# A change to a kernel

A Trainium2 kernel in raw Bass. Each change is traced through the code before it is run; then its result is given, and at the end why.

## The inputs

From the reference program:

~~~python
D_MODEL = 1024
BATCH = 1
SEQ = 512
DEPTH = 2
SSM_WIDTH = D_MODEL // 2
SSM_GROUP = 16
SSM_GROUPS = SSM_WIDTH // SSM_GROUP
SSM_STATE = 64
POOL_WIDTH = D_MODEL // 2
POOL_WINDOWS = (2, 4, 8, 16)
POOL_GROUP = POOL_WIDTH // len(POOL_WINDOWS)
HEAD_DIM = 64
N_HEADS = (D_MODEL // 2) // HEAD_DIM
N_KV_HEADS = 2
GQA_GROUP = N_HEADS // N_KV_HEADS
ATTN_WIDTH = N_HEADS * HEAD_DIM
KV_WIDTH = N_KV_HEADS * HEAD_DIM
BRANCH_WIDTH = D_MODEL // 2
N_BRANCH = 3
CMP_BLOCK = 32
CMP_STRIDE = 16
CMP_HIDDEN = 256
SEL_BLOCK = 64
SEL_TOP = 16
WINDOW = 512
Q_BLOCK = 64
ROPE_THETA = 10000.0
FF_HIDDEN = -(-8 * D_MODEL // (3 * 256)) * 256
DEEPNORM_ALPHA = (2 * DEPTH) ** 0.25
DEEPNORM_BETA = (8 * DEPTH) ** -0.25
LN_EPS = 1e-5
NEG = -1e30
IN_SIZES = (SSM_WIDTH, POOL_WIDTH, ATTN_WIDTH) + (KV_WIDTH,) * 6 + (3 * N_HEADS, N_BRANCH * D_MODEL)
IN_WIDTH = sum(IN_SIZES)
IN_OFFSETS = tuple(sum(IN_SIZES[:i + 1]) for i in range(len(IN_SIZES) - 1))
~~~

The reference program's inputs, by name, type and shape:

~~~text
x: float32 [1, 512, 1024]
positions: int32 [1, 512]
w_in: float32 [2, 1024, 5400]
ssm_a_re: float32 [2, 32, 64]
ssm_a_im: float32 [2, 32, 64]
ssm_log_dt: float32 [2, 32]
ssm_b_re: float32 [2, 32, 64, 16]
ssm_b_im: float32 [2, 32, 64, 16]
ssm_c_re: float32 [2, 32, 16, 64]
ssm_c_im: float32 [2, 32, 16, 64]
ssm_d: float32 [2, 512]
ssm_w_glu: float32 [2, 512, 1024]
pool_w: float32 [2, 4, 128, 128]
pool_scale: float32 [2, 512]
cmp_pos: float32 [2, 2, 32, 64]
cmp_w1: float32 [2, 2, 2048, 256]
cmp_b1: float32 [2, 2, 256]
cmp_w2: float32 [2, 2, 256, 64]
w_branch: float32 [2, 3, 512, 1024]
w_out: float32 [2, 1024, 1024]
ln_g: float32 [2, 2, 1024]
ln_b: float32 [2, 2, 1024]
ffn_w_in: float32 [2, 1024, 5632]
ffn_w_out: float32 [2, 2816, 1024]
~~~

## The kernel

This version passes the check below. Parts that the changes do not touch are left out, as marked.

~~~python
import math
from contextlib import ExitStack
import numpy as np
import concourse.bass as bass
from concourse import mybir
D, S, L, P = 1024, 512, 2, 128
KD = D // P
FF = 2816
KF = FF // P
HD, CH, NCMP, CSTR = 64, 256, 31, 16
NP = 32
SG, SC, SN = 32, 16, 64
# ... lines 13 to 31 left out
OC = OGL + NGL
OO = OC + 2 * NC
OF = OO + NO
OG = OF + NF
NSLAB = OG + NG
ACT_OUTS = OGL
DGL, DC, DF = 0, 8, 40
# ... lines 39 to 53 left out
def build_program(nc, wstream, w1s, smalls, norms, consts, xin, pos, out):
# ... lines 55 to 59 left out
    ADD, SUB, MUL, MAX, MIN = ALU.add, ALU.subtract, ALU.mult, ALU.max, ALU.min
# ... lines 61 to 64 left out
    used = {}
    def place(name, at, shape, dt=f32):
        n = 1
        for d in shape[1:]:
            n *= d
        used[name] = (at, at + n)
        return nc.alloc_sbuf_tensor_at(name, shape, dt, offset=base + 4 * at)
# ... lines 72 to 84 left out
    raw = own("raw", [P, 2, 1024])
    whi = own("whi", [P, 2, 1024], f32r)
    wlo = own("wlo", [P, 2, 1024], f32r)
    big_at = top[0]
# ... lines 89 to 92 left out
    xt = place("xt", xf_at, [P, 4, D])
# ... lines 94 to 101 left out
    ys_at = top[0]
# ... lines 103 to 108 left out
    kv_at = top[0]
# ... lines 110 to 117 left out
    gq = own("gq", [P, 4, 24])
# ... lines 119 to 123 left out
    at = big_at + 8192 + 10 * S
# ... lines 125 to 144 left out
    at = big_at + 4096
# ... lines 146 to 150 left out
    at = xf_at
# ... lines 152 to 156 left out
    at = big_at + 8192
# ... lines 158 to 170 left out
    at = ys_at
# ... lines 172 to 179 left out
    rt1 = place("rt1", big_at + 20480 + 512, [P, S])
    rt2 = place("rt2", big_at + 20480 + 1024, [P, S])
    at = big_at + 12288
# ... lines 183 to 188 left out
    qraw_a = place("qraw_a", big_at + 11776, [P, S])
    qsh_a = place("qsh_a", big_at + 3584, [P, S])
    pc_a = place("pc_a", big_at + 10880, [P, 4, 2, NP])
    qraws = (qraw_a, qraw_b)
    qhi = place("qhi", big_at + 19200, [P, S], f32r)
    qlo = place("qlo", big_at + 19712, [P, S], f32r)
    krh = place("krh", used["sm"][0] + SM["bre"][0], [P, 2, S], f32r)
    krl = place("krl", used["kro"][0], [P, 2, S], f32r)
    qt1 = place("qt1", used["toep"][0] + S, [P, S])
    assert at <= big_at + 20480
    pla = place("pla", xf_at, [P, 4, S])
    plb = place("plb", xf_at + 2048, [P, 4, S])
    gt = place("gt", kv_at, [P, S])
    gv = place("gv", kv_at + 512, [P, S])
# ... lines 203 to 212 stand in the diff
    ctx = ExitStack()
    with ctx:
# ... lines 215 to 220 stand in the diff
        x_in = [sem("x_in_%d" % g) for g in range(4)]
        x_hi, x_ready = sem("x_hi"), sem("x_ready")
        consts_in, small_head_in, small_in = sem("consts_in"), sem("small_head_in"), sem("small_in")
        w1_in = [sem("w1_keys_in"), sem("w1_values_in")]
        rope_arg, rope_done = sem("rope_arg"), sem("rope_done")
        toep_zero = sem("toep_zero")
        qgate_psum, qgate_copied, qgate_tok, qgate_tanh = (sem(n) for n in ("qgate_psum", "qgate_copied", "qgate_tok", "qgate_tanh"))
        k_shifted, krot_done = [sem("k_rope_shifted"), sem("k_cmp_shifted")], sem("krot_done")
        vtok_psum, vtok_ready = sem("vtok_psum"), sem("vtok_ready")
        z_perm, z_ready = sem("z_perm"), sem("z_ready")
        z2_in = [sem("z2_keys_in"), sem("z2_values_in")]
        hid_tok, hid_copied, hid_psum, hid_biased, hid_ready = (
            sem(n) for n in ("hid_tok", "hid_copied", "hid_psum", "hid_biased", "hid_ready"))
        kc_psum, kc_ready = sem("kc_psum"), sem("kc_ready")
        masks_ready = sem("masks_ready")
        gelu_arg, gelu_tanh = sem("gelu_arg"), sem("gelu_tanh")
        dt_ready, angle_ready, sincos_ready = (sem(n) for n in ("dt_ready", "angle_ready", "sincos_ready"))
        lam_ready, eph_ready = (sem(n) for n in ("lam_ready", "eph_ready"))
        u_stored, u8_in = sem("u_stored"), [sem("u8_in_%d" % j) for j in range(4)]
        mats_even_ready, vt_psum, vt_ready, ka_psum, ka_copied, k_stored, k_zeroed = (
            sem(n) for n in ("mats_even_ready", "vt_psum", "vt_ready", "ka_psum", "ka_copied", "k_stored", "k_zeroed"))
        mats_ready = [mats_even_ready, sem("mats_odd_ready")]
        vmat_ready = sem("vmat_ready")
        toep_in = [sem("toep_in_even"), sem("toep_in_odd")]
        x_state_psum, x_state_taken, h_ready, y_psum, y8_ready, yt_psum, yfm_in = (sem(n) for n in ("x_state_psum", "x_state_taken", "h_ready", "y_psum", "y8_ready", "yt_psum", "yfm_in"))
        ygelu_ready, ys_hi, ys_ready = sem("ygelu_ready"), sem("ys_hi"), sem("ys_ready")
        qrot_psum, q_shifted, q_ready = sem("qrot_psum"), sem("q_shifted"), sem("q_ready")
        cs_psum, cs_taken, cs_shift, cs_exp, cs_ready, cs_tpsum, cs_tready = (
            sem(n) for n in ("cs_psum", "cs_taken", "cs_shift", "cs_exp", "cs_ready", "cs_tpsum", "cs_tready"))
        s_psum, s_max, s_exp, s_ratio, p_first, p_second, s_tpsum, pt_first, pt_second, o_psum, o_hi, o_ready = (
            sem(n) for n in ("s_psum", "s_max", "s_exp", "s_ratio", "p_first", "p_second", "s_tpsum", "pt_first", "pt_second", "o_psum", "o_hi", "o_ready"))
        pool_ready, mix_psum, mix_hi_ready, mix_ready = sem("pool_ready"), sem("mix_psum"), sem("mix_hi_ready"), sem("mix_ready")
        glu_tanh, glu_raw, glu_hi, glu_ready = sem("glu_tanh"), sem("glu_raw"), sem("glu_hi"), sem("glu_ready")
        mg_tanh, mg_raw, mg_hi, mg_ready = sem("mg_tanh"), sem("mg_raw"), sem("mg_hi"), sem("mg_ready")
        t_psum, ln_var, ln_sd, ln_scalars, ln_first, ln_second, xt_psum, ln_x = (
            sem(n) for n in ("t_psum", "ln_var", "ln_sd", "ln_scalars", "ln_first", "ln_second", "xt_psum", "ln_x"))
        ff_tanh, ff_raw, ff_hi, ff_ready = sem("ff_tanh"), sem("ff_raw"), sem("ff_hi"), sem("ff_ready")
        x_stored, x_back = sem("x_stored"), sem("x_back")
        out_done = sem("out_done")
# ... lines 260 to 265 stand in the diff
            return (4, 5, 2, 3)[c] if first else c
        def token_view(buf, half, g):
            return buf[:, 2 * half:2 * half + 2, 2 * P * g:2 * P * g + 2 * P].rearrange("p t (m j) -> p m t j", j=P)
        def block_view(buf, half, g):
            return buf[:, 2 * g:2 * g + 2, 2 * P * half:2 * P * half + 2 * P].rearrange("p m (t j) -> p m t j", j=P)
# ... lines 271 to 309 left out
        def _(sp):
            sp.dma_start(raw[:, 0, :], wstream[0, :, :]).then_inc(raw_loaded[0], 16)
            sp.wait_ge(x_hi, 2)
            sp.dma_start(raw[:, 1, :], wstream[1, :, :]).then_inc(raw_loaded[1], 16)
            with sp.Fori(0, L * NSLAB // 2 - 1) as h:
                for s in range(2):
                    sp.wait_ge(lo_ready, h * 2 + (s + 3))
                    sp.dma_start(raw[:, s, :], wstream[ds(h * 2 + (s + 2), 1), :, :].rearrange("a p n -> p (a n)"))\
                        .then_inc(raw_loaded[s], 16)
            for half in range(2):
                for g in range(4):
                    if g % 2 == 0:
                        sp.wait_ge(ln_x, (2 * L - 1) * 8 + 2 * half + g // 2 + 1)
                    else:
                        sp.wait_ge(x_ready, 2 * L * 8 + 2 * half + g // 2 + 1)
                    part = slice(2 * half, 2 * half + 2), slice(2 * P * g, 2 * P * g + 2 * P)
                    sp.dma_start(out[:, part[0], part[1]], xt[:, part[0], part[1]]).then_inc(out_done, 16)
            sp.wait_ge(out_done, 128)
        @block.gpsimd
        def _(pool):
            def wait(signal, value):
                pool.drain()
                pool.wait_ge(signal, value)
                pool.tensor_tensor(carry[:, 0:1], carry[:, 1:2], carry[:, 1:2], ADD)
# ... lines 334 to 342 left out
            wait(x_in[3], 16)
# ... lines 344 to 351 left out
            def cmul(orr, oi, ar, ai, br, bi, t1, t2):
# ... lines 353 to 355 left out
                tt(orr, t1, t2, SUB)
# ... lines 357 to 361 left out
            for l in range(L):
                if l:
                    wait(mix_ready, l * 4 + 1)
                    load_head(l)
                    load_small(l)
                def load_w1():
# ... lines 368 to 374 stand in the diff
                    for t in range(4):
                        pool.dma_start(scr_x[:, t, :], xt[:, t, :]).then_inc(x_stored, 16)
                wait(sincos_ready, l + 1)
                pool.memset(php[:, 0, 0, :], 1.0)
# ... lines 379 to 381 left out
                for w in (1, 2, 4):
                    lo, n = slice(1, w + 1), slice(w + 1, 2 * w + 1)
                    pr, pi = bc(php[:, 0, w, :], 1, w), bc(php[:, 1, w, :], 1, w)
                    cmul(php[:, 0, n, :], php[:, 1, n, :], php[:, 0, lo, :], php[:, 1, lo, :], pr, pi, lam[:, 0, lo, :], lam[:, 1, lo, :])
# ... lines 386 to 388 left out
                if l == 0:
                    wait(slab_done, 4)
# ... lines 391 to 405 left out
                def shift_q(j):
                    slab = first_slab(j - 1)
                    wait(act_out_freed, l * ACT_OUTS + 2 + (slab + 1))
# ... lines 409 to 416 left out
                for t in range(4):
                    wait(slab_done, l * NSLAB + OC + 15 + t + 3)
                    pool.dma_start(xt[:, t, :], (scr_x if l else xin)[:, t, :]).then_inc(x_back, 16)
        @block.tensor
        def _(pe):
            def products(bank, slot, blocks, hi, lo, first=True, last=True):
                for i, (blk, k) in enumerate(blocks):
                    wh = whi[:, slot, blk * P:blk * P + P]
                    wl = wlo[:, slot, blk * P:blk * P + P]
                    pe.matmul(ps[:, bank, :], wh, hi[:, k, :], start=first and i == 0, stop=False)
                    pe.matmul(ps[:, bank, :], wh, lo[:, k, :], start=False, stop=False)
                    m = pe.matmul(ps[:, bank, :], wl, hi[:, k, :], start=False, stop=last and i == len(blocks) - 1)
                return m
            def x_slab(h, c, bank, freed, o):
# ... lines 431 to 442 stand in the diff
                return m
            def residual(n, fh):
                if n % 2 == 0 and fh == 0:
                    pe.wait_ge(x_back, (n // 2 + 1) * 64)
                for t in range(4):
                    for m in range(4):
                        pe.matmul(ps[:, tile_bank(fh, t), P * m:P * m + P], xt[:, t, P * (4 * fh + m):P * (4 * fh + m) + P], ident,
                                  start=m == 0, stop=False, is_transpose=True)
            def token_products(slot, fh, t, k0, hi, lo, last):
                dst = ps[:, tile_bank(fh, t), :]
                for q in range(2):
                    a, b = hi[:, k0 + q, P * t:P * t + P], lo[:, k0 + q, P * t:P * t + P]
                    wh, wl = whi[:, slot, S * q:S * q + S], wlo[:, slot, S * q:S * q + S]
                    pe.matmul(dst, a, wh, start=False, stop=False)
                    pe.matmul(dst, a, wl, start=False, stop=False)
                    m = pe.matmul(dst, b, wh, start=False, stop=last and q == 1)
                return m
            def turn_back(n, half, rt):
                if half == 0 or n == 2 * L - 1:
                    pe.wait_ge(ln_first, n + half + 1)
                pe.wait_ge(ln_second, n * 4 + 2 + 2 * half)
                for g in range(4):
                    for m in range(2):
                        for t in range(2):
                            x = pe.transpose(ps[:, turned_bank(half, g), 2 * P * m + P * t:2 * P * m + P * t + P],
                                             rt[:, 2 * half + t, 2 * P * g + P * m:2 * P * g + P * m + P], ident)
                    x.then_inc(xt_psum, 1)
            def to_tokens(n, at, pairs, hi, lo, freed, taken, each, rt):
                for fh in range(2):
                    if fh:
                        pe.wait_ge(dve_out_freed, freed)
                    residual(n, fh)
                    for s in range(pairs - 2 * fh):
                        c = at + fh * pairs + s
                        pe.wait_ge(lo_ready, c + 3)
                        if fh == 0:
# ... lines 479 to 486 stand in the diff
                    token_products(a % 2, 1, t, k, hi, lo, False)
                pe.wait_ge(lo_ready, b + 3)
                for t in (0, 1):
                    token_products(b % 2, 1, t, k + 2, hi, lo, True).then_inc(t_psum, 1)
                for t in (2, 3):
                    m = token_products(a % 2, 1, t, k, hi, lo, False)
                m.then_inc(slab_done, 1)
                token_products(b % 2, 1, 2, k + 2, hi, lo, True).then_inc(t_psum, 1)
# ... lines 495 to 512 stand in the diff
                ao = l * ACT_OUTS
                do = l * DVE_OUTS
                first_pair(l * 2, l * NSLAB, xt)
                for i in range(2, NA1):
                    x_slab(hl_ + i // 2, i % 2, i % 2, act_out_freed, ao + (i + 1))
                pe.wait_ge(small_in, l * 16 + 16)
                wg = smv("wg", KD, 32)
                for k in range(KD):
                    m = pe.matmul(ps[32 * (k % 4):32 * (k % 4) + 32, 7, :].rearrange("p (t j) -> p t j", j=P), wg[:, k, :],
                                  xt[:, :, P * k:P * k + P], start=k < 4, stop=k >= 4)
# ... lines 523 to 529 left out
                def a2_slab(i):
                    x_slab(hl_ + (OA2 + i - i % 2) // 2, i % 2, i % 2, act_out_freed, ao + OA2 + (i + 1))
# ... lines 532 to 708 left out
                def part_slab(n, k0, k1):
                    if k0 == 0:
                        pe.wait_ge(lo_ready, l * NSLAB + (n + 3))
                        pe.wait_ge(act_out_freed, ao + (n + 2))
                    m = products(6, n % 2, [(k, k) for k in range(k0, k1)], xh, xl, k0 == 0, k1 == KD)
                    if k1 == KD:
                        m.then_inc(slab_done, 1)
# ... lines 716 to 762 left out
                with pe.Fori(0, NGL // 2) as i:
# ... lines 764 to 766 left out
                    for c in range(2):
                        pe.wait_ge(lo_ready, h * 2 + (c + 3))
                        pe.wait_ge(dve_out_freed, do + DGL + i * 4 + (2 * c + 2))
                        products(2 * c, c, four, ysh, ysl)
                        products(2 * c + 1, c, four_up, ysh, ysl).then_inc(slab_done, 1)
                pe.wait_ge(mix_ready, l * 4 + 5)
                pe.wait_ge(dve_out_freed, do + DC + 2)
                for c in range(2 * NC):
                    q, pr = c % 5, c // 5
                    first = do + DC + 8 * pr
# ... lines 777 to 780 left out
                    pe.wait_ge(lo_ready, l * NSLAB + OC + c + 3)
                    if q == 0:
                        pe.wait_ge(mg_tanh, l * 4 + pr + 1)
                    else:
                        pe.wait_ge(dve_out_freed, first + {1: 4, 4: 8}[q])
                    if c == 1:
                        pe.wait_ge(glu_ready, l * 4 + 4)
                    hi, lo = {0: (plh, pll), 1: (glh, gll), 4: (nsh, nsl)}[q]
                    products(bank, c % 2, four, hi, lo)
                    products(bank + 1, c % 2, four_up, hi, lo).then_inc(slab_done, 1)
                to_tokens(l * 2, l * NSLAB + OO, KD // 2, mgh, mgl, do + 4 + DF, mg_ready, lambda s: l * 4 + s + 1, xt)
                first_pair(l * 2 + 1, l * NSLAB + OF, xt)
                for c in (2, 3):
                    x_slab(hl_ + OF // 2, c, c, dve_out_freed, do + DF + (c + 1))
                with pe.Fori(0, NF // 4 - 1) as i:
                    for c in range(4):
                        h = hl_ + OF // 2 + 2 + i * 2
                        x_slab(h, c, c, dve_out_freed, do + DF + 4 + i * 4 + (c + 1))
                to_tokens(l * 2 + 1, l * NSLAB + OG, KF // 2, hh, hl, do + 4 + DVE_OUTS, ff_ready, lambda s: l * KF + 2 * s + 2, xt)
            turn_back(2 * L - 1, 1, xt)
        @block.scalar
        def _(act):
            def split_hi(h, c):
# ... lines 804 to 809 stand in the diff
                pair = slice(2 * half, 2 * half + 2)
                act.wait_ge(ln_var, n * 2 + half + 1)
                act.activation(lnrs[:, pair], lnrs[:, pair], ACT.Sqrt).then_inc(ln_sd, 1)
            def normalized(n, half, rt):
                act.wait_ge(ln_scalars, n * 2 + half + 1)
                for t in (2 * half, 2 * half + 1):
                    for fh in (0, 1) if half and n < 2 * L - 1 else (1,):
                        x = act.activation(rt[:, t, S * fh:S * fh + S], ps[:, tile_bank(fh, t), :], ACT.Identity,
                                           bias=lnnb[:, t:t + 1], scale=lnrs[:, t:t + 1])
                    x.then_inc(ln_second, 1)
            def gained(n, half, g, rt, last):
                if last and g % 2:
                    return
                act.wait_ge(xt_psum, n * 8 + 4 * half + g + 1)
                for m in range(2):
                    at = n % 2 * 16 + 2 * g + m
                    gain, shift = nrm[:, n // 2, at:at + 1], nrm[:, n // 2, at + 8:at + 9]
# ... lines 827 to 843 stand in the diff
            def x_part(buf, q):
                return buf[:, 2 * (q // 2):2 * (q // 2) + 2, 4 * P * (q % 2):4 * P * (q % 2) + 4 * P].rearrange("p t (m j) -> p m t j", j=P)
            def x_blocks(buf, q):
                return buf[:, 4 * (q % 2):4 * (q % 2) + 4, 2 * P * (q // 2):2 * P * (q // 2) + 2 * P].rearrange("p m (t j) -> p m t j", j=P)
            for q in range(4):
                part = slice(2 * (q // 2), 2 * (q // 2) + 2), slice(4 * P * (q % 2), 4 * P * (q % 2) + 4 * P)
                act.dma_start(xt[:, part[0], part[1]], xin[:, part[0], part[1]]).then_inc(x_in[q], 16)
            for q in range(4):
                act.wait_ge(x_in[q], 16)
                act.activation(x_blocks(xh, q), x_part(xt, q), ACT.Copy).then_inc(x_hi, 1)
                if q == 0:
                    split_hi(0, 0)
            split_hi(0, 1)
            for l in range(L):
                hl_ = l * (NSLAB // 2)
                ao = l * ACT_OUTS
# ... lines 860 to 866 stand in the diff
                    for t in range(9):
                        act.activation(rp[:, t, :], st[:, 1, :], ACT.Exp, scale=float(t))
                    act.activation(php[:, 1, 1, :], st[:, 2, :], ACT.Sin)
                    act.activation(php[:, 0, 1, :], st[:, 3, :], ACT.Sin).then_inc(sincos_ready, 1)
# ... lines 871 to 904 left out
                act.activation(gqt[:, :], ps[:, 7, :], ACT.Copy).then_inc(qgate_copied, 1)
# ... lines 906 to 948 left out
                act.activation(gq[:, :, :].rearrange("p t c -> p (t c)"), ps[:, 7, 0:96], ACT.Tanh, scale=0.5).then_inc(qgate_tanh, 1)
# ... lines 950 to 971 left out
                def y_back(b, j, bank):
                    act.wait_ge(yt_psum, b + 1)
                    act.activation(yfm[:, j, :].rearrange("p (h t n) -> p h t n", h=2, t=4),
                                   ps[:, bank, :].rearrange("p (t h n) -> p h t n", h=2, t=4), ACT.Copy).then_inc(yfm_in, 1)
                def b1_split(i):
                    split_hi(hl_ + OB1 // 2, i)
                def u_out(i, n, bank):
                    slab_out(hl_, n)
                    act.activation(upool[:, i, :], ps[:, bank, :], ACT.Copy).then_inc(act_out_freed, 1)
# ... lines 981 to 983 left out
                def query_out(j, n, bank):
                    slab_out(hl_, n)
                    act.activation(att_bufs(j)[0][:, :], ps[:, bank, :], ACT.Copy, scale=SCALE).then_inc(act_out_freed, 1)
# ... lines 987 to 1051 left out
                def heads_out(j):
                    act.wait_ge(o_psum, l * 4 + (j + 1))
                    act.activation(nsh[:, j, :], ps[:, 7, :], ACT.Copy).then_inc(o_hi, 1)
# ... lines 1055 to 1059 left out
                def mix_hi(g):
                    act.wait_ge(mix_psum, l * 4 + (g + 1))
                    act.activation(plh[:, g, :], ps[:, mix_bank(g), :], ACT.Copy, scale=smv("psc")[:, g:g + 1]).then_inc(mix_hi_ready, 1)
                for i in range(32):
# ... lines 1064 to 1067 left out
                    if u < 4:
                        act.activation(probt[:, i % 2, :, 0:w], ps[:, 2, 0:2 * w].rearrange("p (v n) -> p v n", v=2), ACT.Copy).then_inc(pt_first, 1)
                    else:
                        act.activation(probt[:, i % 2, 0, 0:w], ps[:, 2, 0:w], ACT.Copy).then_inc(pt_first, 1)
# ... lines 1072 to 1092 left out
                    if u == 2:
                        act.wait_ge(cs_tpsum, b + 1)
                        act.activation(pct[:, :], ps[0:2 * NP, 3, :], ACT.Copy).then_inc(cs_tready, 1)
# ... lines 1096 to 1106 left out
                with act.Fori(0, NGL // 2) as i:
                    h = hl_ + OGL // 2 + i
                    for c in range(2):
                        split_hi(h, c + 1)
                        slab_out(h, c)
                        act.activation(gt[:, :], ps[:, 2 * c + 1, :], ACT.Tanh, scale=0.5).then_inc(glu_tanh, 1)
                        act.wait_ge(glu_raw, l * 4 + i * 2 + (c + 1))
                        act.activation(glh[:, ds(i * 2 + c, 1), :].rearrange("p a n -> p (a n)"), gv[:, :], ACT.Copy, scale=0.5).then_inc(glu_hi, 1)
                def merged_hi(pr):
                    act.wait_ge(mg_raw, l * 4 + pr + 1)
                    act.activation(mgh[:, 2 * pr:2 * pr + 2, :], acc[:, :, :], ACT.Copy, scale=0.5 / ALPHA).then_inc(mg_hi, 1)
                for c in range(2 * NC):
                    split_hi(hl_ + OC // 2, c + 1)
                    if c % 5 == 3:
                        slab_out(hl_ + OC // 2, c)
                        act.activation(tg2[:, :, :].rearrange("p b n -> p (b n)"), ps[:, 0:2, :].rearrange("p b n -> p (b n)"), ACT.Tanh, scale=0.5)\
                           .then_inc(mg_tanh, 1)
# ... lines 1124 to 1139 stand in the diff
                            act.activation(hh[:, ds(i * 2 + c // 2, 1), :].rearrange("p a n -> p (a n)"), fb[:, c // 2, :], ACT.Copy, scale=0.5 / ALPHA)\
                               .then_inc(ff_hi, 1)
                ff_pairs(hl_ + OF // 2, 0, True)
# ... lines 1143 to 1155 stand in the diff
                return dve.tensor_tensor(o, a, b, op)
            def cmul(orr, oi, ar, ai, br, bi, t1, t2, conj=False, neg_i=False):
                tt(t1, ar, br, MUL)
                tt(t2, ai, bi, MUL)
                dve.drain()
                tt(orr, t1, t2, ADD if conj else SUB)
# ... lines 1162 to 1165 left out
                if neg_i:
                    return dve.scalar_tensor_tensor(oi, t1, -1.0, t2, MUL, SUB)
                return tt(oi, t1, t2, SUB if conj else ADD)
            def cmul4(orr, oi, ar, ai, br, bi, t, conj=False, taken=None):
# ... lines 1170 to 1176 left out
                tt(orr, t[0], t[1], ADD if conj else SUB)
                return tt(oi, t[2], t[3], SUB if conj else ADD)
# ... lines 1179 to 1193 left out
            def first_stats(done):
                dve.wait_ge(slab_done, done)
                for t in range(4):
                    dve.bn_stats(lnst[:, t, 0, :], ps[:, tile_bank(0, t), :])
            def second_stats(n, t, done):
                if t < 3:
                    dve.wait_ge(t_psum, n * 3 + t + 1)
                else:
                    dve.wait_ge(slab_done, done)
                dve.bn_stats(lnst[:, t, 1, :], ps[:, tile_bank(1, t), :])
                dve.drain()
                dve.bn_aggr(lnmv[:, t, :], lnst[:, t, :, :].rearrange("p f s -> p (f s)"))
            def variances(half):
                pair = slice(2 * half, 2 * half + 2)
                dve.drain()
                dve.tensor_scalar(lnrs[:, pair], lnmv[:, pair, 1], EPS / ALPHA ** 2, None, ADD).then_inc(ln_var, 1)
            def scalars(n, half):
                pair = slice(2 * half, 2 * half + 2)
                dve.wait_ge(ln_sd, n * 2 + half + 1)
                dve.reciprocal(lnrs[:, pair], lnrs[:, pair])
                dve.drain()
                dve.scalar_tensor_tensor(lnnb[:, pair], lnmv[:, pair, 0], -1.0, lnrs[:, pair], MUL, MUL).then_inc(ln_scalars, 1)
            def halves(n, half, g, rt, last):
                if last:
                    if g % 2:
                        dve.wait_ge(xt_psum, n * 8 + 4 * half + g + 1)
                        for m in range(2):
                            at = n % 2 * 16 + 2 * g + m
                            src = ps[:, turned_bank(half, g), 2 * P * m:2 * P * m + 2 * P].rearrange("p (t j) -> p t j", j=P)
                            x = dve.tensor_scalar(token_view(rt, half, g)[:, m, :, :], src, nrm[:, n // 2, at:at + 1], nrm[:, n // 2, at + 8:at + 9], MUL, ADD)
                        x.then_inc(x_ready, 1)
                    return
                dve.wait_ge(ln_x, n * 8 + 4 * half + g + 1)
                x, hi = token_view(rt, half, g), block_view(xh, half, g)
# ... lines 1228 to 1262 stand in the diff
            dve.memset(tiny[:, 1:2], 0.0).then_inc(slab_done, 2)
            dve.memset(tiny[:, 2:3], 0.0).then_inc(act_out_freed, 2)
            dve.memset(tiny[:, 3:4], 0.0).then_inc(dve_out_freed, 4)
            dve.memset(tiny[:, 5:6], 0.0).then_inc(o_ready, 1)
            dve.memset(tiny[:, 6:7], 0.0).then_inc(mix_ready, 1)
# ... lines 1268 to 1284 left out
            for q in range(4):
# ... lines 1286 to 1289 left out
                tt(xl[:, v[0], v[1]].rearrange(four, j=P), x, xh[:, v[0], v[1]].rearrange(four, j=P).bitcast(f32), SUB).then_inc(x_ready, 2)
# ... lines 1291 to 1293 left out
            for l in range(L):
                hl_ = l * (NSLAB // 2)
# ... lines 1296 to 1474 left out
                def query_parts(j):
# ... lines 1476 to 1479 left out
                    tt(qlo[:, :], q[:, :], qhi[:, :].bitcast(f32), SUB).then_inc(q_ready, 1)
# ... lines 1481 to 1489 left out
                def compressed_shift(j):
# ... lines 1491 to 1494 left out
                    tt(pc[:, :, :, :], pc[:, :, :, :], per_column(mc), SUB).then_inc(cs_shift, 1)
# ... lines 1496 to 1512 left out
                def scale(i):
# ... lines 1514 to 1519 left out
                    tt(rat, rat, gq[:, t, 6 * j + 1 + br:6 * j + 5 + br:3], MUL).then_inc(s_ratio, 1)
                    dve.drain()
                    dve.tensor_scalar(prob[:, i % 3, 1, 0:n], prob[:, i % 3, 1, 0:n], rat[:, 1:2], None, MUL).then_inc(p_second, 1)
                def heads_low(j):
                    dve.wait_ge(o_hi, l * 4 + (j + 1))
                    tt(nsl[:, j, :], ps[:, 7, :], nsh[:, j, :].bitcast(f32), SUB).then_inc(o_ready, 1)
# ... lines 1526 to 1536 left out
                def gelu_low(j):
                    dve.wait_ge(ys_hi, l * 4 + (j + 1))
                    dve.scalar_tensor_tensor(ysl[:, j, :].rearrange("p (n t) -> p n t", t=TAP), ygt[:, :].rearrange("p (t n) -> p n t", n=NCH), 0.5,
                                             ysh[:, j, :].rearrange("p (n t) -> p n t", t=TAP).bitcast(f32), MUL, SUB).then_inc(ys_ready, 1)
# ... lines 1541 to 1550 left out
                def pool_sums(k, g):
                    w, src, dst = 1 << k, (upool, pla, plb, pla)[k], (pla, plb, pla, plb)[k]
# ... lines 1553 to 1611 left out
                with dve.Fori(0, NGL // 2) as i:
                    h = hl_ + OGL // 2 + i
                    for c in range(2):
# ... lines 1615 to 1619 left out
                        dve.scalar_tensor_tensor(gll[:, o, :].rearrange("p a n -> p (a n)"), gv[:, :], 0.5,
                                                 glh[:, o, :].rearrange("p a n -> p (a n)").bitcast(f32), MUL, SUB).then_inc(glu_ready, 1)
# ... lines 1622 to 1627 left out
                for c in range(2 * NC):
                    h = hl_ + OC // 2
                    split_lo(h, c + 1)
                    q, pr = c % 5, c // 5
                    flat = "p b n -> p (b n)"
                    if q == 0 and pr:
                        low_parts(pr - 1)
                    if q in (0, 1):
                        dst = (acc, tmp)[q]
                        gate = 2 * pr + 8 * (1 - q)
                        dve.drain()
                        slab_out(h, c)
                        dve.scalar_tensor_tensor(dst[:, :, :].rearrange(flat), gates[:, gate:gate + 2, :].rearrange(flat), 1.0,
                                                 ps[:, 2 * q:2 * q + 2, :].rearrange(flat), ADD, MUL).then_inc(dve_out_freed, 2)
                    if q == 4:
                        slab_out(h, c)
                        dve.wait_ge(mg_tanh, l * 4 + pr + 2)
                        dve.scalar_tensor_tensor(tmp[:, :, :].rearrange(flat), tg2[:, :, :].rearrange(flat), 1.0,
                                                 ps[:, 2:4, :].rearrange(flat), ADD, MUL).then_inc(dve_out_freed, 4)
                    if q in (1, 4):
                        dve.drain()
                        x = tt(acc[:, :, :], acc[:, :, :], tmp[:, :, :], ADD)
# ... lines 1650 to 1664 stand in the diff
                            split_lo(h, c + 1)
                        p = c // 2
                        if c % 2 == 0:
                            dve.wait_ge(ff_tanh, l * KF + i * 2 + (p + 1))
# ... lines 1669 to 1675 stand in the diff
                            dve.scalar_tensor_tensor(hl[:, o, :].rearrange("p a n -> p (a n)"), fb[:, p, :], 0.5 / ALPHA,
                                                     hh[:, o, :].rearrange("p a n -> p (a n)").bitcast(f32), MUL, SUB).then_inc(ff_ready, 1)
                            dve.drain()
                            dve.memset(tiny[:, 0:1], 0.0).then_inc(dve_out_freed, 2)
# ... lines 1680 to 1687 stand in the diff
    heads = np.concatenate([np.r_[h * HD:(h + 1) * HD] for j in range(4) for h in (j, j + 4)])
    stream = np.zeros((L, NSLAB, P, 8, P), f)
    def chunks(w, cols):
        return w[:, cols].reshape(-1, P, len(cols)).transpose(1, 0, 2)
    for l in range(L):
        n = 0
        def put(*parts):
            nonlocal n
            at = 0
            for part in parts:
                stream[l, n, :, at:at + part.shape[1], :] = part
                at += part.shape[1]
            n += 1
        def cols(a):
            return np.arange(a, a + P)
        for a in (1792, 2048, 1536, 1664, 1920, 2176):
            put(chunks(w_in[l], cols(a)))
        for j in range(4):
            put(chunks(w_in[l], cols(P * j)))
# ... lines 1707 to 1724 left out
        for m in range(4):
            put(chunks(v["ssm_w_glu"][l], cols(P * m)), chunks(v["ssm_w_glu"][l], cols(512 + P * m)))
        br = [w_br[l, 0], w_br[l, 1], w_br[l, 2][heads]]
        for m in range(0, 8, 2):
            for b in (1, 0):
                put(chunks(br[b], cols(P * m)), chunks(br[b], cols(P * (m + 1))))
            for c in (0, 1):
                put(chunks(w_in[l], cols(gate0 + P * (16 + m + c))))
            put(chunks(br[2], cols(P * m)), chunks(br[2], cols(P * (m + 1))))
        def by_tokens(w):
            rows = w.reshape(-1, 2, P, 2, 4, P).transpose(3, 0, 2, 1, 4, 5)
            for half in rows:
                for pair in half:
                    put(pair.reshape(P, 8, P))
        by_tokens(v["w_out"][l])
        for i in range(KF):
            put(chunks(v["ffn_w_in"][l], cols(P * i)))
# ... lines 1742 to 1747 stand in the diff
        a, b = SM[name]
        sm[:, :, a:b] = x.reshape(L, P, b - a)
    def by_state(x):
        return np.moveaxis(x.reshape(L, GP, 2 * SN, *x.shape[3:]), 1, 2)
    fill("are", by_state(v["ssm_a_re"]))
    fill("aim", by_state(v["ssm_a_im"]))
    fill("ldt", by_state(np.broadcast_to(v["ssm_log_dt"][:, :, None], (L, SG, SN))))
# ... lines 1755 to 1758 left out
    dsk = np.zeros((L, P, SG), f)
    dsk[:, 0:SC, :] = v["ssm_d"].reshape(L, SG, SC).transpose(0, 2, 1)
    fill("dsk", dsk)
    fill("psc", v["pool_scale"].reshape(L, 4, P).transpose(0, 2, 1))
    fill("b1", v["cmp_b1"].reshape(L, 4, P).transpose(0, 2, 1))
    g24 = [2304 + b * 8 + kv * 4 + j for j in range(4) for kv in range(2) for b in range(3)]
    wg = np.zeros((L, P, KD, 32), f)
    wg[:, :, :, 0:24] = v["w_in"][:, :, g24].reshape(L, KD, P, 24).transpose(0, 2, 1, 3)
    fill("wg", wg)
    fill("wpool", v["pool_w"].transpose(0, 2, 1, 3))
    fill("w2", v["cmp_w2"].reshape(L, 4, P, HD).transpose(0, 2, 1, 3))
# ... lines 1770 to 1814 left out
~~~

## The check

Each version is built for the chip and then run in the instruction-level simulator with its race detector on. The run must end, and the outputs must be finite and agree with the reference within bounds. A version can fail by a data race, a semaphore race, a deadlock, NaN or inf, wrong values, a read of memory that it has not written, or a refusal by the build. The simulator fills memory that was never written with NaN and refuses most reads of bytes that still belong to an earlier tile.

## Change 1, to the kernel above

~~~diff
--- before.py
+++ after.py
@@ -203,10 +203,16 @@
     acc = place("acc", kv_at, [P, 2, S])
     tmp = place("tmp", kv_at + 1024, [P, 2, S])
     tg2 = place("tg2", big_at + 20480, [P, 2, S])
-    lnst = place("lnst", kv_at + 1024, [P, 4, 2, 6])
-    lnmv = place("lnmv", kv_at + 1024 + 48, [P, 4, 2])
-    lnrs = place("lnrs", kv_at + 1024 + 56, [P, 4])
-    lnnb = place("lnnb", kv_at + 1024 + 64, [P, 4])
+    gq_at = used["gq"][0]
+    lnst = place("lnst", gq_at, [P, 4, 2, 6])
+    lnmv = place("lnmv", gq_at + 48, [P, 4, 2])
+    lnrs = place("lnrs", gq_at + 56, [P, 4])
+    lnnb = place("lnnb", gq_at + 64, [P, 4])
+    next_hi, next_lo = [], []
+    for at in ([big_at + 16384 + 1024 * i for i in range(4)], [kv_at, kv_at + 1024, kv_at + 2048, ys_at + 3072]):
+        k = len(next_hi)
+        next_hi.append([place("next_hi%d%d" % (k, i), at[i], [P, 1024], f32r) for i in range(2)])
+        next_lo.append([place("next_lo%d%d" % (k, i), at[2 + i], [P, 1024], f32r) for i in range(2)])
     ft = place("ft", ys_at, [P, 2, S])
     fa = place("fa", ys_at + 1024, [P, 2, S])
     fb = place("fb", ys_at + 2048, [P, 2, S])
@@ -215,6 +221,7 @@
         ps = ctx.enter_context(nc.psum_tensor("ps", [P, 8, S], f32))
         def sem(name):
             return ctx.enter_context(nc.semaphore(name))
+        pair_done = sem("pair_done")
         raw_loaded = [sem("raw_loaded_even"), sem("raw_loaded_odd")]
         hi_ready, lo_ready, slab_done = sem("hi_ready"), sem("lo_ready"), sem("slab_done")
         act_out_freed, dve_out_freed = sem("act_out_freed"), sem("dve_out_freed")
@@ -260,6 +267,8 @@
         block = ctx.enter_context(nc.Block())
         def tile_bank(fh, t):
             return 4 + t if fh == 0 else t
+        def split_early(n):
+            return n < 2 * L - 1
         def turned_bank(half, g):
             return (4, 5, 0, 1)[g] if half == 0 else (6, 7, 2, 3)[g]
         def f_bank(first, c):
@@ -368,7 +377,7 @@
                     for j in range(2):
                         pool.dma_start(w1[:, j, :], w1s[ds(l * 2 + j, 1), :, :].rearrange("a p n -> p (a n)")).then_inc(w1_in[j], 16)
                 if l:
-                    wait(slab_done, l * NSLAB + 2)
+                    wait(slab_done, l * NSLAB + 4)
                     load_w1()
                 if l:
                     wait(ln_x, l * 16)
@@ -431,12 +440,13 @@
                 pe.wait_ge(lo_ready, h * 2 + (c + 3))
                 pe.wait_ge(freed, o)
                 products(bank, c % 2, [(k, k) for k in range(KD)], xh, xl).then_inc(slab_done, 1)
-            def x_quarter(n, half, g, x_before):
+            def x_quarter(n, c, half, g):
                 cols = slice(2 * P * half, 2 * P * half + 2 * P)
-                dst = ps[:, 4 + n % 2, cols]
-                pe.wait_ge(x_ready, x_before + 4 * half + g + 1)
+                dst = ps[:, 4 + c, cols]
+                hi, lo = (next_hi[(n - 1) % 2][c], next_lo[(n - 1) % 2][c]) if n else (whi[:, c, :], wlo[:, c, :])
+                pe.wait_ge(x_ready, n * 8 + 4 * half + g + 1)
                 for k in (2 * g, 2 * g + 1):
-                    wh, wl = whi[:, n % 2, k * P:k * P + P], wlo[:, n % 2, k * P:k * P + P]
+                    wh, wl = hi[:, k * P:k * P + P], lo[:, k * P:k * P + P]
                     pe.matmul(dst, wh, xh[:, k, cols], start=k == 0, stop=False)
                     pe.matmul(dst, wh, xl[:, k, cols], start=False, stop=False)
                     m = pe.matmul(dst, wl, xh[:, k, cols], start=False, stop=k == KD - 1)
@@ -479,8 +489,9 @@
                             pe.wait_ge(taken, each(s))
                         for t in range(4):
                             m = token_products(c % 2, fh, t, 2 * s, hi, lo, fh == 0 and s == pairs - 1)
-                        m.then_inc(slab_done, 1)
-                a, b = at + 2 * pairs - 2, at + 2 * pairs - 1
+                        m.then_inc(slab_done, 3 if split_early(n) and fh and s == pairs - 3 else 1)
+                a = at + 2 * pairs - (0 if split_early(n) else 2)
+                b = a + 1
                 k = 2 * pairs - 4
                 pe.wait_ge(lo_ready, a + 3)
                 for t in (0, 1):
@@ -495,18 +506,26 @@
                 turn_back(n, 0, rt)
                 token_products(b % 2, 1, 3, k + 2, hi, lo, True).then_inc(slab_done, 1)
             def first_pair(n, at, rt):
-                pe.wait_ge(lo_ready, at + 3)
+                if n == 0:
+                    for c in range(2):
+                        pe.wait_ge(lo_ready, c + 3)
+                        for g in range(4):
+                            x_quarter(n, c, 0, g)
+                    for c in range(2):
+                        for g in range(4):
+                            m = x_quarter(n, c, 1, g)
+                        m.then_inc(slab_done, 1)
+                    return
+                pe.wait_ge(lo_ready, at + 2)
+                for g, c in ((0, 0), (1, 0), (0, 1), (1, 1), (2, 0), (2, 1), (3, 0), (3, 1)):
+                    if (g, c) == (3, 0):
+                        turn_back(n - 1, 1, rt)
+                    x_quarter(n, c, 0, g)
                 for g in range(4):
-                    x_quarter(at, 0, g, n * 8)
-                if n:
-                    turn_back(n - 1, 1, rt)
-                pe.wait_ge(lo_ready, at + 4)
-                for g in range(4):
-                    x_quarter(at + 1, 0, g, n * 8)
-                for c in range(2):
-                    for g in range(4):
-                        m = x_quarter(at + c, 1, g, n * 8)
-                    m.then_inc(slab_done, 1)
+                    for c in range(2):
+                        m = x_quarter(n, c, 1, g)
+                        if g == 3:
+                            m.then_inc(pair_done, 1)
             ident = cnv("ident")
             for l in range(L):
                 hl_ = l * (NSLAB // 2)
@@ -804,6 +823,22 @@
                 act.wait_ge(raw_loaded[c % 2], (h + (c // 2 + 1)) * 16)
                 act.wait_ge(slab_done, h * 2 + (c + 1))
                 act.activation(whi[:, c % 2, :], raw[:, c % 2, :], ACT.Copy).then_inc(hi_ready, 1)
+            def split_hi_next(n, c, i):
+                act.wait_ge(raw_loaded[c % 2], (c // 2 + 1) * 16)
+                act.activation(next_hi[n % 2][i][:, :], raw[:, c % 2, :], ACT.Copy).then_inc(hi_ready, 1)
+            def split_hi_last(c):
+                act.wait_ge(raw_loaded[c % 2], (c // 2 + 1) * 16)
+                act.wait_ge(slab_done, c - 1)
+                act.activation(whi[:, c % 2, :], raw[:, c % 2, :], ACT.Copy).then_inc(hi_ready, 1)
+            def out_stage_split(n, at, c, pairs):
+                if not split_early(n) or c < 2 * pairs - 2:
+                    split_hi(0, at + c)
+                else:
+                    split_hi_next(n, at + c, c - (2 * pairs - 2))
+            def out_stage_last(n, at, pairs):
+                if split_early(n):
+                    split_hi_last(at + 2 * pairs)
+                    split_hi_last(at + 2 * pairs + 1)
             def slab_out(h, c):
                 act.wait_ge(slab_done, h * 2 + (c + 3))
             def deviations(n, half):
@@ -827,17 +862,13 @@
                     src = ps[:, turned_bank(half, g), 2 * P * m:2 * P * m + 2 * P].rearrange("p (t j) -> p t j", j=P)
                     x = act.activation(token_view(rt, half, g)[:, m, :, :], src, ACT.Identity, bias=shift, scale=gain)
                 x.then_inc(ln_x, 1)
-            def ln_part(n, next_slab, rt):
+            def ln_part(n, rt):
                 last = n == 2 * L - 1
                 deviations(n, 0)
                 normalized(n, 0, rt)
-                if not last:
-                    split_hi(0, next_slab)
                 for g in range(4):
                     gained(n, 0, g, rt, last)
                 deviations(n, 1)
-                if not last:
-                    split_hi(0, next_slab + 1)
                 normalized(n, 1, rt)
                 for g in range(4):
                     gained(n, 1, g, rt, last)
@@ -860,7 +891,10 @@
                 def a1_split(i):
                     split_hi(hl_ + i // 2, i % 2 + 1)
                 def a1_out(i):
-                    slab_out(hl_ + i // 2, i % 2)
+                    if l and i < 2:
+                        act.wait_ge(pair_done, l * 4 + i - 1)
+                    else:
+                        slab_out(hl_ + i // 2, i % 2)
                     act.activation(pa[:, i, :], ps[:, i % 2 if i > 1 else 4 + i, :], ACT.Copy).then_inc(act_out_freed, 1)
                 def first_powers():
                     act.wait_ge(angle_ready, l + 1)
@@ -1124,16 +1158,20 @@
                     if c % 5 == 0 and c:
                         merged_hi(c // 5 - 1)
                 for c in range(1, NO):
-                    split_hi(0, l * NSLAB + OO + c)
+                    out_stage_split(l * 2, l * NSLAB + OO, c, KD // 2)
                     if c == 1:
                         merged_hi(3)
-                ln_part(l * 2, l * NSLAB + OF, xt)
+                out_stage_last(l * 2, l * NSLAB + OO, KD // 2)
+                ln_part(l * 2, xt)
                 def ff_pairs(h, i, first):
                     for c in range(4):
                         if not (first and c == 0):
                             split_hi(h, c + 1)
                         if c % 2 == 0:
-                            slab_out(h, c)
+                            if first and c == 0:
+                                act.wait_ge(pair_done, l * 4 + 1)
+                            else:
+                                slab_out(h, c)
                             act.activation(ft[:, c // 2, :], ps[:, f_bank(first, c), :], ACT.Tanh, scale=0.5).then_inc(ff_tanh, 1)
                         else:
                             act.wait_ge(ff_raw, l * KF + i * 2 + (c // 2 + 1))
@@ -1143,13 +1181,17 @@
                 with act.Fori(0, NF // 4 - 1) as i:
                     ff_pairs(hl_ + OF // 2 + 2 + i * 2, i + 1, False)
                 for c in range(1, NG):
-                    split_hi(0, l * NSLAB + OG + c)
-                ln_part(l * 2 + 1, (l + 1) * NSLAB, xt)
+                    out_stage_split(l * 2 + 1, l * NSLAB + OG, c, KF // 2)
+                out_stage_last(l * 2 + 1, l * NSLAB + OG, KF // 2)
+                ln_part(l * 2 + 1, xt)
         @block.vector
         def _(dve):
             def split_lo(h, c):
                 dve.wait_ge(hi_ready, h * 2 + (c + 1))
                 dve.tensor_tensor(wlo[:, c % 2, :], raw[:, c % 2, :], whi[:, c % 2, :].bitcast(f32), SUB).then_inc(lo_ready, 1)
+            def split_lo_next(n, c, i):
+                dve.wait_ge(hi_ready, c + 1)
+                dve.tensor_tensor(next_lo[n % 2][i][:, :], raw[:, c % 2, :], next_hi[n % 2][i][:, :].bitcast(f32), SUB).then_inc(lo_ready, 1)
             def slab_out(h, c):
                 dve.wait_ge(slab_done, h * 2 + (c + 3))
             def tt(o, a, b, op):
@@ -1228,35 +1270,33 @@
                 dve.tensor_copy(hi, x)
                 dve.drain()
                 tt(block_view(xl, half, g), x, hi.bitcast(f32), SUB).then_inc(x_ready, 1)
-            def ln_part(n, next_slab, rt):
+            def ln_part(n, done, rt):
                 def first_columns(half):
                     for t in (2 * half, 2 * half + 1):
                         x = dve.tensor_scalar(rt[:, t, 0:S], ps[:, tile_bank(0, t), :], lnmv[:, t, 0:1], lnrs[:, t:t + 1], SUB, MUL)
                     x.then_inc(ln_first, 1)
                 last = n == 2 * L - 1
-                second_stats(n, 0, next_slab + 2)
-                second_stats(n, 1, next_slab + 2)
+                second_stats(n, 0, done)
+                second_stats(n, 1, done)
                 variances(0)
                 scalars(n, 0)
                 first_columns(0)
-                second_stats(n, 2, next_slab + 2)
-                if not last:
-                    split_lo(0, next_slab)
+                second_stats(n, 2, done)
                 halves(n, 0, 0, rt, last)
                 if last:
                     halves(n, 0, 1, rt, last)
-                second_stats(n, 3, next_slab + 2)
+                if not last:
+                    halves(n, 0, 1, rt, last)
+                second_stats(n, 3, done)
                 variances(1)
                 if last:
                     scalars(n, 1)
                     first_columns(1)
                     halves(n, 0, 3, rt, last)
                 else:
-                    halves(n, 0, 1, rt, last)
+                    halves(n, 0, 2, rt, last)
                     scalars(n, 1)
-                    for g in (2, 3):
-                        halves(n, 0, g, rt, last)
-                    split_lo(0, next_slab + 1)
+                    halves(n, 0, 3, rt, last)
                 for g in range(4):
                     halves(n, 1, g, rt, last)
             dve.memset(tiny[:, 0:1], 0.0).then_inc(lo_ready, 2)
@@ -1650,15 +1690,21 @@
                         dve.drain()
                     if q == 4:
                         x.then_inc(mg_raw, 1)
-                def stage(at, pairs, last_low=False):
+                def stage(n, at, pairs):
                     for c in range(1, 2 * pairs):
                         if c == pairs + 1:
                             first_stats(at + pairs + 2)
-                        split_lo(0, at + c)
-                        if c == 1 and last_low:
+                        if split_early(n) and c > 2 * pairs - 3:
+                            split_lo_next(n, at + c, c - (2 * pairs - 2))
+                        else:
+                            split_lo(0, at + c)
+                        if c == 1 and n % 2 == 0:
                             low_parts(3)
-                stage(l * NSLAB + OO, KD // 2, True)
-                ln_part(l * 2, l * NSLAB + OF, xt)
+                    if split_early(n):
+                        split_lo(0, at + 2 * pairs)
+                        split_lo(0, at + 2 * pairs + 1)
+                stage(l * 2, l * NSLAB + OO, KD // 2)
+                ln_part(l * 2, l * NSLAB + OF + 4, xt)
                 def ff_pairs(h, i, first):
                     for c in range(4):
                         if not (first and c == 0):
@@ -1669,7 +1715,10 @@
                             dve.scalar_tensor_tensor(fa[:, p, :], ft[:, p, :], 1.0, ps[:, f_bank(first, c), :], ADD, MUL)
                         else:
                             dve.drain()
-                            slab_out(h, c)
+                            if first and c == 1:
+                                dve.wait_ge(pair_done, l * 4 + 2)
+                            else:
+                                slab_out(h, c)
                             tt(fb[:, p, :], fa[:, p, :], ps[:, f_bank(first, c), :], MUL).then_inc(ff_raw, 1)
                             dve.wait_ge(ff_hi, l * KF + i * 2 + (p + 1))
                             o = ds(i * 2 + p, 1)
@@ -1680,8 +1729,8 @@
                 ff_pairs(hl_ + OF // 2, 0, True)
                 with dve.Fori(0, NF // 4 - 1) as i:
                     ff_pairs(hl_ + OF // 2 + 2 + i * 2, i + 1, False)
-                stage(l * NSLAB + OG, KF // 2)
-                ln_part(l * 2 + 1, (l + 1) * NSLAB, xt)
+                stage(l * 2 + 1, l * NSLAB + OG, KF // 2)
+                ln_part(l * 2 + 1, (l + 1) * NSLAB + (4 if split_early(l * 2 + 1) else 2), xt)
 def packed(v):
     f = np.float32
     w_in, w_br = v["w_in"], v["w_branch"]
@@ -1742,6 +1791,9 @@
             put(chunks(v["ffn_w_in"][l], cols(FF + P * i)))
         by_tokens(v["ffn_w_out"][l])
         assert n == NSLAB
+    flat = stream.reshape(L * NSLAB, P, 8, P)
+    for at in [l * NSLAB + OF for l in range(L)] + [l * NSLAB for l in range(1, L)]:
+        flat[at - 2:at + 2] = flat[[at, at + 1, at - 2, at - 1]]
     w1s = v["cmp_w1"].reshape(L * 2, 16, P, CH).transpose(0, 2, 1, 3).reshape(L * 2, P, 16 * CH)
     sm = np.zeros((L, P, NSM), f)
     def fill(name, x):
~~~

### Trace

1. Hunks in order.
- `lnst/lnmv/lnrs/lnnb` move from `kv_at + 1024` to the `gq` bytes. `next_hi`/`next_lo` are added: set 0 at `big_at + 16384..20480`, set 1 at `kv_at..kv_at + 3072` plus `ys_at + 3072..4096`.
- Semaphore `pair_done` and helper `split_early` (n = 0, 1, 2) are added.
- The pool wait before `load_w1` goes from +2 to +4.
- `x_quarter` takes weights from `next_*` when n > 0.
- `to_tokens` gets an increment of 3 and new a, b. `first_pair` is reordered over banks 4 and 5 and increments `pair_done`.
- ACT gets `split_hi_next` and `split_hi_last`, loses splits from `ln_part`, and has new waits in `a1_out` and `ff_pairs`.
- DVE gets the matching splits, a reordered `ln_part` and new `done` values.
- The packing swaps two pairs of slabs.

2. Packing. `flat[at - 2:at + 2] = flat[[at, at + 1, at - 2, at - 1]]` has an index list on the right, which copies. For at = OF, positions OF-2 and OF-1 hold the first two FF slabs, and OF and OF+1 hold the last two out slabs. In the OO stage (base o, pairs 4, OF = o+8), slabs o+6 and o+7 are the next ones. PE uses o..o+3 for fh 0, o+4 and o+5 for fh 1, then a = o+8 and b = o+9 with k = 4 and 6. Those are the old last slabs. In the OG stage (pairs 11), fh 0 uses g..g+10, fh 1 uses g+11..g+19, next is g+20 and g+21, and a = g+22. The streams agree.

3. `slab_done` counts. It starts at 2, so after o+4 it is o+7, and after o+5 the increment of 3 gives o+10. After a it is o+11, and after b o+12 = OF+4. The old count after both FF slabs was also OF+4, and the new `first_pair` adds none. OF+2 therefore brings OF+5, which `slab_out` for slab OF+2 expects. Does the jump release any waiter early? `split_hi` of OF+2 needs OF+3, reached only after a; that of OF+3 needs OF+4, after b. `second_stats` t = 3 waits for OF+4, the increment after tile 3. The last LN (n = 3) keeps +2. None is early.

4. Slot reuse. `split_hi_last(o+8)` waits for `slab_done >= o+7`; the even slot was last read by o+4, which brings o+7. For o+9 the wait is o+8, and only o+5 passes it, giving o+10. In OG, g+22 waits for g+21, reached by g+18. DVE writes `wlo` after `hi_ready`, so the same wait covers it. This closes.

5. Can the loads deadlock? SP loads o+8 once slab o+6 has its low part: `sp.wait_ge(lo_ready, h * 2 + (s + 3))`. DVE does that in `split_lo_next`, after `hi_ready` from `split_hi_next`, which waits only for raw. `first_stats(at + pairs + 2)` needs slabs o..o+3, which PE finishes without o+6. ACT's `split_hi_last` needs o+4 and o+5 from PE, which need neither next slab. No cycle.

6. Next weights at PE. `pe.wait_ge(lo_ready, at + 2)`, with an initial 2, means at slabs split, OF-1 among them. Indices agree: `split_hi_next(n)` writes set n % 2, and `first_pair` n reads (n-1) % 2. Low parts follow high parts through `hi_ready`, so both are written before the read.

7. Banks in the reordered `first_pair`. `turned_bank(0, g)` is 4, 5, 0, 1. The first quarter writes bank 4 after `x_ready` n*8+1, which follows `ln_x` for g = 0, so ACT has read bank 4. Bank 5 is first written at (0,1), after (1,0) waited for n*8+2, so g = 1 is read. Earlier reads of banks 4 and 5 by `first_columns(0)` precede `ln_first`. Do the accumulation groups clear one another? c = 0 and c = 1 lie in different banks; the half-0 groups of both end at (3,1) before half 1 starts. By the PSUM page of the Trainium skill, a later starting matmul clears bits and not data, so half 0 survives.

8. Waits across PE, ACT and DVE in LN. PE does `turn_back(n, 0)`, tile 3, quarters g = 0 to 2, then `turn_back(n-1, 1)`. DVE does halves 0 and 1, `second_stats(3)`, `variances(1)`, half 2, `scalars(1)`, half 3. ACT does gained 0 to 3, `deviations(1)`, `normalized(1)`. Quarter g = 2 needs half 2, which precedes `scalars(1)`; `turn_back(., 1)` needs `ln_second`, which needs `ln_scalars` and no later quarter. Half 3 needs only `ln_x` 4, from `turn_back(n, 0)`. No cycle. The removed splits carried no ordering that these operands need: `scalars` still drains and `variances` drains first.

9. `pair_done`: two per n >= 1, so n = 1 gives 1, 2; n = 2 gives 3, 4; n = 3 gives 5, 6. `a1_out` at l = 1 waits for 3 and 4; `ff_pairs` waits on ACT for 1 and 5, on DVE for 2 and 6. PE alone increments it. For layer 0, n = 0 still increments `slab_done`, and `slab_out` stays.

10. `load_w1` at l = 1: NSLAB+2 would now pass after g+19, with token products still reading. The new +4 comes with the last product. Correct.

11. LN statistics in `gq`: 48 + 8, then 56..60 and 64..68, within 96 words. `gq` is read by DVE in `scale`, before `first_stats` on the same engine, with drains between. In layer 1 ACT rewrites it after all LN parts, since qgate follows `x_ready`. This also keeps `lnst` off set 1.

12. Set 0 bytes. The write at o+6 follows raw load o+6, hence the low part of o+4, hence `low_parts(3)`, and PE is past the merge. If `hh`/`hl` later cover them, the first such write follows `ff_raw`, hence `pair_done` 2 or 6. `ft/fa/fb` end at `ys_at + 3072`, so set 1's last buffer lies beyond them; `acc/tmp/gt/gv` are dead by then. Where `mgh/mgl` sit, and which layer-1 scratch lies in `kv_at..+3072` or `ys_at + 3072..`, is in lines left out. `a1_out(0)` may write `pa` while c = 1 still reads its `next` pair; the place of `pa` is also left out.

13. Weighing. Counts, slots, banks and cycles all close. The riskiest new access is PE's read of `next_lo[1][1]` late in `first_pair`. Its writer is closed by `pe.wait_ge(lo_ready, at + 2)`, but its next overwriter is not fully printed. No printed line breaks the version, so a pass is the likely result, with a data race on set 1 or set 0 as the main alternative.

Verdict before the run: it passes the check (chance of passing: 75 in 100).

### Result

The version passed the check.

## Why change 1 passed

A near version failed with a data race:

~~~text
PsumBankConflict: PSUM bank conflict (core 0): PE WRITE(ps) and the earlier Activation READ(ps) both use PSUM bank 5, partitions 0-31, and nothing orders them: the earlier instruction is Activation instruction #401 and engine PE is only synchronized with Activation instructions through #399.
Prior Instruction I-9491 : ACT Activation out=[dt.float32@xt_57_set+384:[[4096, 128], [1024, 2], [1, 128]]] in=[dt.float32@ps_set+2816:[[4096, 128], [1, 256]], dt.float32@nrm_76_set+11:[[64, 128], [1, 1]], dt.float32@nrm_76_set+3:[[64, 128], [1, 1]], 0] func=ActivationFunctionType.Identity  update:S[ln_x]++1
[cut]
~~~

From that version to this one:

~~~diff
--- before.py
+++ after.py
@@ -518,9 +518,8 @@
                     return
                 pe.wait_ge(lo_ready, at + 2)
-                for g in range(4):
-                    if g == 3:
+                for g, c in ((0, 0), (1, 0), (0, 1), (1, 1), (2, 0), (2, 1), (3, 0), (3, 1)):
+                    if (g, c) == (3, 0):
                         turn_back(n - 1, 1, rt)
-                    for c in range(2):
-                        x_quarter(n, c, 0, g)
+                    x_quarter(n, c, 0, g)
                 for g in range(4):
                     for c in range(2):
@@ -1287,4 +1286,6 @@
                 if last:
                     halves(n, 0, 1, rt, last)
+                if not last:
+                    halves(n, 0, 1, rt, last)
                 second_stats(n, 3, done)
                 variances(1)
@@ -1294,8 +1295,7 @@
                     halves(n, 0, 3, rt, last)
                 else:
-                    halves(n, 0, 1, rt, last)
+                    halves(n, 0, 2, rt, last)
                     scalars(n, 1)
-                    for g in (2, 3):
-                        halves(n, 0, g, rt, last)
+                    halves(n, 0, 3, rt, last)
                 for g in range(4):
                     halves(n, 1, g, rt, last)
~~~

The riskiest place is the reuse of PSUM bank 5 at the start of `first_pair`. `turned_bank(0, 1)` is 5, so ACT's `gained` for g = 1 reads the bank that `dst = ps[:, 4 + c, cols]` overwrites for c = 1.

This version walks `((0, 0), (1, 0), (0, 1), ...`. Before bank 5 is first written, (1, 0) has run `pe.wait_ge(x_ready, n * 8 + 4 * half + g + 1)`, that is n*8 + 2. DVE increments `x_ready` for g = 1 only after waiting in `halves` for `ln_x`, which ACT raises when its bank-5 read is done. Bank 4 is covered by n*8 + 1.

The near version ran c = 0 and c = 1 inside each g. Its first bank-5 write followed only n*8 + 1. The message fits: `ps_set+2816` is 5*512 + 256, bank 5, m = 1; `xt` offset 384 is 256 + 128, so g = 1; `nrm` offsets 3 and 11 are its gain and shift for n = 0. PE was synchronized through #399, not #401.

The deciding rule comes from the message and the PSUM page: a TensorE write and a ScalarE read of one bank and quadrant must be ordered.

The trace in hindsight. The forecast was right. Step 7 decided it: bank 5 is written after (1, 0) has waited for n*8 + 2, exactly what the near version lacked.

Step 11 is false in "In layer 1 ACT rewrites it after all LN parts". Layer 1 runs `ln_part(2)` and `ln_part(3)` later; only layer 0's two parts precede that rewrite.

The counts in steps 3, 4, 9 and 10 recount correctly. Step 12 left open the places of `pa`, `mgh`, `mgl` and layer-1 scratch, and steps 11 and 12 rest partly on left-out lines. The pass shows that the checker met no fault there; it settles nothing about the chip. Step 13 named `next_lo[1][1]` as riskiest rather than bank 5.

To carry over. When a change reorders matmuls that reuse PSUM banks another engine still reads, check for each bank that the wait before its first write covers that bank's last read, not only the read of a neighbouring bank.
